# A change to a kernel

A Trainium2 kernel in raw Bass. Each change is traced through the code before it is run; then its result is given, and at the end why.

## The inputs

From the reference program:

~~~python
D_MODEL = 2048
BATCH = 1
SEQ = 512
DEPTH = 1
D_MIX = D_MODEL
NSA_HEADS = 8
NSA_KV_HEADS = 2
NSA_GROUP = NSA_HEADS // NSA_KV_HEADS
NSA_HEAD_DIM = 128
NSA_WIDTH = NSA_HEADS * NSA_HEAD_DIM
NSA_KV_WIDTH = NSA_KV_HEADS * NSA_HEAD_DIM
CMP_BLOCK = 32
CMP_STRIDE = 16
SLC_BLOCK = 64
SLC_TOP_N = 16
WINDOW = 512
SLC_QBLK = 64
WIN_QBLK = 128
RWKV_WIDTH = D_MIX - NSA_WIDTH
RWKV_HEAD_DIM = 64
RWKV_HEADS = RWKV_WIDTH // RWKV_HEAD_DIM
DECAY_LORA = 64
AAA_LORA = 64
SHIFT_COLS = 3 * RWKV_WIDTH + DECAY_LORA + AAA_LORA
NUM_BUCKETS = 32
MAX_DISTANCE = 1024
NORM_EPS = 1e-6
RWKV_GN_EPS = 64e-5
COL_Q = NSA_WIDTH
COL_KV = 6 * NSA_KV_WIDTH
COL_GATE = 3 * NSA_HEADS
COL_ZA = NSA_WIDTH
COL_ZB = RWKV_WIDTH
IN_COLS = COL_Q + COL_KV + COL_GATE + COL_ZA + SHIFT_COLS + COL_ZB
DEPTH_2 = 2
CHUNK = 64
Q_BLOCK = 128
N_MIXERS = 2
EPS = 1e-6
A_HEADS = 16
A_NOPE = 128
A_ROPE = 64
A_QK = A_NOPE + A_ROPE
A_V = 128
A_Q_LORA = 512
A_KV_LORA = 512
A_WIDTH = A_HEADS * A_V
def setup_inputs(seed=0):
    out = dict(first_inputs(seed))
    for name, value in second_inputs(seed + 1).items():
        if name != "x":
            out[name + "_2"] = value
    return out
def setup_inputs(seed=0):
    import zlib
    import numpy as np
    out = dict(_drawn_inputs(seed))
    spreads = {}
    factors = {'cmp_pos_k': 8.0,
     'rwkv_ln_b': 3.672,
     'a_norm_2': 8.0,
     'a_q_norm_2': 8.0,
     'a_kv_norm_2': 8.0,
     'a_q_gain_2': 8.0,
     'a_k_gain_2': 8.0,
     'b_norm_2': 4.89,
     'b_q_gain_2': 8.0,
     'b_k_gain_2': 8.0,
     'b_lambda_q2_2': 36.07,
     'b_lambda_k2_2': 9.693,
     'b_subln_2': 178.058,
     'b_lambda_q1_2': 2.824,
     'b_lambda_k1_2': 5.071}
    for name, (base, spread) in spreads.items():
        noise = np.random.default_rng([zlib.crc32(name.encode()), seed]).standard_normal(out[name].shape)
        drawn = base * np.exp(spread * noise) if base else spread * noise
        out[name] = __import__('jax').numpy.asarray(drawn.astype(out[name].dtype))
    for name, factor in factors.items():
        out[name] = (out[name] * factor).astype(out[name].dtype)
    return out
~~~

## The kernel

This version passes the check below. Parts that the changes do not touch are left out, as marked.

~~~python
from contextlib import ExitStack, contextmanager
import numpy as np
import concourse.bass as bass
from concourse import mybir
F32 = mybir.dt.float32
F32R = mybir.dt.float32r
I32 = mybir.dt.int32
ALU = mybir.AluOpType
ACT = mybir.ActivationFunctionType
AX = mybir.AxisListType.X
P = 128
T = 512
# ... lines 13 to 33 left out
AH, AV = 16, 128
# ... lines 35 to 37 left out
BH = 8
# ... lines 39 to 47 left out
    at, out = 0, {}
# ... lines 49 to 52 left out
def constants():
# ... lines 54 to 57 left out
        at, w = cols[name]
# ... lines 59 to 63 left out
    swap = np.zeros((P, P))
# ... lines 65 to 101 left out
        at = base
# ... lines 103 to 118 left out
def aligned(nc):
    return (nc.sbuf_base + 31) // 32 * 32
class Kernel:
    def __init__(self, nc, ctx, dram):
        self.nc, self.ctx, self.d = nc, ctx, dram
        cc, nconst = const_cols()
        at = [aligned(nc)]
# ... lines 126 to 133 left out
        self.XHT, self.XLT = ([x[:, c, :] for c in range(KT)] for x in (self.XH, self.XL))
        at.append(aligned(nc))
# ... lines 136 to 148 stand in the diff
        self.MIXD = [nc.dram_tensor(f"mixed_scratch_{x}", [KT, P, T], F32).ap() for x in ("hi", "lo")]
# ... lines 150 to 166 left out
    def sb(self, name, shape, dt=F32):
        return self.ctx.enter_context(self.nc.sbuf_tensor(name, shape, dt))
    def sem(self, name):
        if self.scoped is None:
            return self.ctx.enter_context(self.nc.semaphore(name))
        self.scoped.append(self.nc.alloc_semaphore(name=name))
# ... lines 173 to 181 left out
        at, n = self.cc[name]
# ... lines 183 to 186 left out
        at, out = 0, []
# ... lines 188 to 194 left out
def f32(ap):
    return ap.bitcast(F32)
# ... lines 197 to 203 left out
        at = 0
# ... lines 205 to 220 left out
def start(k, st, res_out):
    nc, d, B, C = k.nc, k.d, k.PSB, k.c
    _, xa, tm, dg, ra, cols = k.arena(8 * T, TB * D, 4 * T, TB * P, 2 * P, 16)
    X = xa.rearrange("p (b n) -> p b n", n=D)
    TM = [tm[:, j * T:(j + 1) * T] for j in range(4)]
# ... lines 226 to 250 left out
    with nc.Block() as block:
# ... lines 252 to 292 left out
                nc.tensor.matmul(RSB[:, b * P:(b + 1) * P], C("ones"), DG[:, b, :], start=True, stop=True).then_inc(spread, 1)
# ... lines 294 to 306 left out
        def _(act):
            A = nc.scalar.activation
            def copy(n):
                b, g = by_act[n]
                to, frm = block_of(b, g)
                act.wait_ge(turned, 4 * b + g + 1)
                A(to, frm, ACT.Copy).then_inc(a_copied, 1)
# ... lines 314 to 335 left out
        def _(dve):
# ... lines 337 to 342 left out
            def scale(c):
                if c >= 4:
                    if c % 2:
                        dve.wait_ge(low_v, c // 2 - 1)
                    else:
                        dve.wait_ge(low_p, c // 2 - 1)
                V.scalar_tensor_tensor(out=TM[c % 4], in0=k.RES[:, c, :], scalar=k.prm("pre_g", c), in1=RSB[:, :], op0=ALU.mult, op1=ALU.mult).then_inc(scaled, 1)
# ... lines 350 to 384 left out
    def add(self, w, c0, k0, nk, width=P):
# ... lines 386 to 389 left out
        self.units.append((parts, nk, sum(width for _, width in parts), self.filled[n % 4]))
# ... lines 391 to 397 left out
        _, nk, width, _ = self.units[n]
# ... lines 399 to 404 left out
        at = 0
# ... lines 406 to 408 left out
    def split_high(self, act, n):
        if n >= len(self.units):
            return
        act.wait_ge(self.s_in[n % 4], self.units[n][3])
        if n >= 4:
            self.used(act, n - 4)
        self.nc.scalar.activation(self.shaped(self.high, n), self.shaped(self.raw, n), ACT.Copy).then_inc(self.s_high, 1)
# ... lines 416 to 420 left out
    def matmuls(self, pe, n, bank, xh, xl, k0, start, stop, part=None):
        _, nk, width, _ = self.units[n]
        if part != 1:
            pe.wait_ge(self.s_low, n + 1)
        mm = self.nc.tensor.matmul
# ... lines 426 to 436 left out
        mm = self.nc.tensor.matmul
# ... lines 438 to 451 left out
        mm = self.nc.tensor.matmul
# ... lines 453 to 459 left out
    def tokens(self, pe, n, bank, blocks, xh, xl, k0, start=True, stop=True):
        _, nk, width, _ = self.units[n]
        pe.wait_ge(self.s_low, n + 1)
        mm = self.nc.tensor.matmul
# ... lines 464 to 491 left out
        for _, _, c0 in order[0:2]:
# ... lines 493 to 497 left out
class Room:
    def __init__(self, k, at):
        self.at = [0, 0, at]
        self.flat = [k.STG[:, :, :].rearrange("p a t -> p (a t)"), k.RES[:, :, :].rearrange("p a t -> p (a t)"), k.AR]
        self.size = [2 * T, KT * T, ARENA]
    def take(self, n):
        for j in range(3):
            if self.at[j] + n <= self.size[j]:
                self.at[j] += n
                return self.flat[j][:, self.at[j] - n:self.at[j]]
        assert False, (n, self.at)
    def tiles(self, n, t=T):
        return self.take(n * t).rearrange("p (a t) -> p a t", t=t)
# ... lines 511 to 514 left out
def nsa(k, st, tiles, ntile, res_out):
    nc, d = k.nc, k.d
    B, C = k.PSB, k.c
# ... lines 518 to 522 left out
    VTF = room.take(4 * TB * HD)
    VT = VTF.rearrange("p (r g b d) -> p r g b d", r=2, g=NKV, b=TB)
    FB = VTF[:, 0:T + P]
# ... lines 526 to 528 left out
    Z, EV, S = room.tiles(2), room.tiles(2), room.tiles(3)
    PTC, TM = room.take(T), room.take(T)
# ... lines 531 to 572 left out
    with nc.Block() as block:
# ... lines 574 to 758 left out
        def _(act):
# ... lines 760 to 780 left out
            def copy(n):
                br, tb = br_tb(n)
                act.wait_ge(s_tr, n + 1)
                if n % 4 == 0 and n >= NI:
                    act.wait_ge(s_pv, n // 4 - 2)
                if br == 2:
                    w = wid(n)
                    A(PTC[0:w, tb * P:(tb + 1) * P], B[2 + n % 2][0:w, 0:P], ACT.Copy).then_inc(s_pt, 1)
                else:
                    A(PT[br][:, 0:tb + 1, tb * P:(tb + 1) * P], B[2 + n % 2][:, 0:(tb + 1) * P].rearrange("p (b t) -> p b t", t=P), ACT.Copy).then_inc(s_pt, 1)
# ... lines 791 to 824 left out
        def _(dve):
# ... lines 826 to 910 left out
            def scale(n):
                h, (br, tb), w, j = n // NI, br_tb(n), wid(n), n % 3
                dve.wait_ge(s_exp, n + 1)
                TS(MX[:, 12 + j:13 + j], MX[:, 8 + j:9 + j], 1e-30, None, ALU.max).then_inc(s_sum, 1)
                dve.wait_ge(s_sum, n + 1)
                V.reciprocal(MX[:, 16 + j:17 + j], MX[:, 12 + j:13 + j]).then_inc(s_rec, 1)
                dve.wait_ge(s_rec, n + 1)
                gc = (1, 2, 0)[br] * NH + h
                TTn(MX[:, 20 + j:21 + j], MX[:, 16 + j:17 + j], G[:, tb, gc:gc + 1], ALU.mult).then_inc(s_gate, 1)
                dve.wait_ge(s_gate, n + 1)
                TS(S[:, j, 0:w], S[:, j, 0:w], MX[:, 20 + j:21 + j], None, ALU.mult).then_inc(s_p, 1)
            def output(h):
                dve.wait_ge(s_pv, 3 * h + 3)
                dve.wait_ge(evac_d, where[ZA0 + h] + 1)
                if h:
                    dve.wait_ge(s_xl, h)
                TTn(TM, B[4 + h % 2][:, :], Z[:, h % 2, :], ALU.mult).then_inc(s_out, 1)
# ... lines 928 to 961 left out
class Marks:
    def __init__(self, k, tag, **order):
        self.order = {e: {n: j + 1 for j, n in enumerate(names)} for e, names in order.items()}
        self.sem = {e: k.sem(f"{tag}_{e}") for e in order}
        self.n = {e: len(names) for e, names in order.items()}
        self.next = dict.fromkeys(order, 0)
    def wait(self, eng, i, *steps):
        for s in steps if i >= 0 else ():
            e, name = s.split(".")
            eng.wait_ge(self.sem[e], i * self.n[e] + self.order[e][name])
    def did(self, instruction, e, name):
        assert self.order[e][name] == self.next[e] % self.n[e] + 1, (e, name, self.next[e] % self.n[e])
        self.next[e] += 1
        instruction.then_inc(self.sem[e], 1)
def rwkv(k, st, tiles, first, OU):
    nc, d = k.nc, k.d
    room = Room(k, 8 * T)
    take = room.take
# ... lines 980 to 985 left out
    AR = k.STG
# ... lines 987 to 997 left out
    SQ = take(T)
# ... lines 999 to 1008 left out
    NL = len(LEVELS)
    C, B = k.c, k.PSB
    DECAY = -float(np.exp(-0.5))
    HC = NCH // 2
    heads, halves, levels = range(2), range(2), range(1, NL)
    A_, B_, K_, V_ = 1, 2, 3, 4
    N = Marks(k, "rwkvp",
              pe=["zw", "za", "ss", "rk", "tV", "tB", "tK", "tA", "bs"],
              act=["sgw", "sqk", "sga", "root", "rb", "ew", "ewi", "ewp", "am", "tokV", "tokB", "tokK", "tokA"],
              dve=["z0", "dr", "mr", "dk", "mk", "dv", "mv", "nmax", "nrec", "scan", "lp", "kn", "ba", "bt", "kp", "kt", "at", "rt", "bo", "wc", "bon"])
    G = Marks(k, "rwkvg", pe=["g0", "g1", "g2", "g3", "lm"], dve=["gb0", "gb1", "gb2", "gb3", "t0a", "tt0a", "t0b"])
    S = Marks(k, "rwkvs",
              pool=[f"lot{l}" for l in levels],
              pe=[f"{x}{h}{l}" for l in levels[:-1] for x in "xt" for h in halves] + ["uv"] + [f"{x}{h}{NL - 1}" for x in "xt" for h in halves] + ["pt0", "pt1", "gt0", "h0", "gt1", "h1", "q", "y"] + [f"s{c}" for c in range(1, NCH - 1)] + ["yf"],
              act=[f"xc{h}{l}" for l in levels for h in halves] + ["uvc", "ptc0", "ptc1"],
              dve=[f"ta{h}{l}" for l in levels for h in halves] + ["gti", "hb", "qt"] + [f"su{c}" for c in range(1, NCH - 1)])
# ... lines 1025 to 1049 left out
    def blk(b):
        return slice(b * P, (b + 1) * P)
# ... lines 1052 to 1059 left out
    with nc.Block() as block:
# ... lines 1061 to 1389 left out
        def _(act):
# ... lines 1391 to 1441 left out
            def out_squares(i):
                E.wait(act, i, "pe.cen")
                E.wait(act, i - 1, "pe.vt")
                if 1 <= i <= NPAIR - KEPT:
                    act.wait_ge(o_spill, 32 * i)
                E.did(A(SQ, B[7][:, :], ACT.Square), "act", "sqy")
                E.did(A(Y, B[7][:, :], ACT.Copy), "act", "yc")
# ... lines 1449 to 1780 left out
class Angles:
# ... lines 1782 to 1784 left out
        self.PF, self.CF, self.ANG, self.KF = t[0:4]
# ... lines 1786 to 1789 left out
        self.DM, self.COS, self.SIN = k.angles()
# ... lines 1791 to 1801 left out
        V = self.k.nc.vector
# ... lines 1803 to 1812 left out
    def turns(self, dve, shift):
        V, ANG, KF, KI = self.k.nc.vector, self.ANG, self.KF, self.KI
# ... lines 1815 to 1826 left out
    def wrap(self, dve, out):
        V, ANG, KF = self.k.nc.vector, self.ANG, self.KF
# ... lines 1829 to 1843 left out
def mixed_out(k, st, OU, angles):
    nc = k.nc
    Y = k.AR[:, 8 * T:24 * T].rearrange("p (c t) -> p c t", t=T)
    SQ, ACC = k.STG, k.AR[:, 30 * T:31 * T]
# ... lines 1848 to 1935 left out
def latent_units(st, w, wq, wkv, w_out):
    KU, QRU, QNU, VU, OU, AU = {}, {}, {}, {}, {}, {}
# ... lines 1938 to 1943 left out
    NP = AH // 2
# ... lines 1945 to 1961 left out
        QRU[i] = q_unit(i, AV, 64)
        QNU[i] = q_unit(i, 0, AV)
# ... lines 1964 to 1968 left out
def latent(k, st, units, res_out):
    nc, d = k.nc, k.d
    B, C = k.PSB, k.c
    heads, steps, halves = range(2), range(TB), range(2)
    NP = AH // 2
# ... lines 1974 to 1976 left out
    def take(n, w=0):
        o[w] += n
        assert o[w] <= ends[w], (w, o)
# ... lines 1980 to 1986 stand in the diff
    Z = [XA[:, 4:6, :], XA[:, 6:8, :]]
# ... lines 1988 to 1993 left out
    DM, COS, SIN = k.angles()
# ... lines 1995 to 2001 left out
    SQO, ACC = k.STG, KPR
    NHI = [k.XHT[c] for c in range(8)] + [k.XLT[c] for c in range(8)]
    NLO = [k.ARR[:, c, :] for c in range(KT)]
    SB, TBK, OB, FB, MB = B[0:2], B[2:4], B[4], B[5:7], B[7]
    OBK = (MB, FB[0], FB[1])
    AU, KU, QRU, QNU, VU, OU = units
# ... lines 2008 to 2016 stand in the diff
    for i in range(NP):
        st.by[KU[i]] = lambda eng, i=i: N.wait(eng, i, "pe.k1")
        st.by[QRU[i]] = lambda eng, i=i: N.wait(eng, i, "pe.qr")
        st.by[QNU[i]] = lambda eng, i=i: N.wait(eng, i, "pe.qn1")
        st.by[VU[i]] = lambda eng, i=i: V_.wait(eng, i, "pe.b")
    O = Marks(k, "mlao", pe=["v0", "v1"], dve=["o0", "o1", "lo"], act=["hi"])
    kp_q, kp_s, kp_m, kp_c, gk = (k.sem("kpe_" + x) for x in ("square", "step", "mul", "sums", "gains"))
    a_evac, a_sig, a_sq, a_sum, a_mean, a_root, a_rec, a_norm, a_hi, a_lo = (k.sem("lat_" + x) for x in (
        "evacuated", "sigmoid", "squares", "summed", "mean", "root", "recip", "normed", "hi", "lo"))
    ev_out = [k.sem(f"lat_stored{j}") for j in halves]
# ... lines 2027 to 2037 left out
    def blk(b):
        return slice(b * P, (b + 1) * P)
# ... lines 2040 to 2046 left out
    with nc.Block() as block:
# ... lines 2048 to 2121 left out
        def _(pe):
            mm = nc.tensor.matmul
# ... lines 2124 to 2130 stand in the diff
                N.did(st.features(pe, KU[i], FB[e][:, :], e * P, CH_, CL, 4), "pe", f"k{e}")
            def sums(src, at, n=1):
# ... lines 2133 to 2135 left out
            def key_sums(i, e):
                N.wait(pe, i, f"act.sk{e}")
                if e == 0:
                    N.wait(pe, i - 1, "dve.meanq")
# ... lines 2140 to 2149 left out
            def rotary(i):
                N.wait(pe, i, "dve.kr0")
# ... lines 2152 to 2164 stand in the diff
            def query_sums(i, e):
                N.wait(pe, i, f"act.sq{e}")
                last = sums(SQ[:, e, :], (2 + e) * TB)
                if e:
                    N.did(last, "pe", "qns")
            def value(i, j):
# ... lines 2171 to 2188 stand in the diff
            def turned(i, u):
                for e in heads:
# ... lines 2191 to 2241 left out
            def mean_square(c):
                pe.wait_ge(a_sq, c + 1)
                mm(SB[c // 4][:, :], C("ones"), SQ[:, c % 3, :], start=(c % 4 == 0), stop=(c % 4 == 3)).then_inc(a_sum, 1)
# ... lines 2245 to 2249 left out
            def rotary_key_swap():
                pe.wait_ge(kp_s, 1)
                mm(FB[0][:, :], C("swap"), KPR, start=True, stop=True).then_inc(kp_m, 1)
            after = {t: [lambda t=t: mean_square(t - 2)] for t in range(2, 10)}
            after.update({10: [rotary_key], 11: [rotary_key_swap], 13: [lambda: key(0, 0), lambda: key(0, 1)], 14: [lambda: key_sums(0, 0), lambda: key_sums(0, 1)],
                          15: [lambda: key_factors(0, 0), lambda: key_factors(0, 1), lambda: rotary(0), lambda: query(0, 0)],
                          16: [lambda: swap(0), lambda: query(0, 1), lambda: rotary_sums(0)], 17: [lambda: query_sums(0, 0), lambda: query_sums(0, 1)],
                          AT - 1: [lambda: scores(0, 0)]})
            first_tiles()
            for t in range(2, AT):
                tile(t)
                for f in after.get(t, ()):
                    f()
            for i in range(NP):
# ... lines 2264 to 2283 left out
                if more:
                    for e in heads:
                        key_factors(q, e)
# ... lines 2287 to 2306 stand in the diff
            out_unit(0, 0, 0)
            values(NP - 1, 1)
            for n in (1, 2):
                out_unit(n, 0, 0)
# ... lines 2311 to 2315 left out
            S.wait(pe, NP - 1, "dve.b31")
# ... lines 2317 to 2319 left out
        def _(act):
            A = nc.scalar.activation
# ... lines 2322 to 2335 stand in the diff
                N.did(A(RS[:, at:at + 2 * TB], RM[:, at:at + 2 * TB], ACT.Sqrt), "act", "root" + x)
# ... lines 2337 to 2346 left out
            def copy(i, u):
                if u == 0:
                    O.wait(act, i - 1, "pe.v1")
                if u == 2:
                    O.wait(act, i, "pe.v0")
                for e in heads:
                    R.wait(act, i, f"pe.t{u}{e}")
                    R.did(A(PT[:, e, :, blk(u % 2)], TBK[e][:, :].rearrange("p (b t) -> p b t", t=P), ACT.Copy), "act", f"c{u}{e}")
# ... lines 2355 to 2379 left out
            def split_ahead(x):
                for c in range(4 * x, 4 * x + 4):
                    act.wait_ge(a_norm, c + 1)
                    A(CH_[c], RAW[:, c, :], ACT.Copy).then_inc(a_hi, 1)
            def rotary_key_square():
                act.wait_ge(a_evac, KPE_TILE + 1)
                act.wait_ge(a_sum, 8)
                A(SQ[:, 2, :], KPR, ACT.Square).then_inc(kp_q, 1)
            def square_and_high(n):
                act.wait_ge(h_add, n + 1)
                A(k.XHT[n], k.RES[:, n, :], ACT.Copy, scale=k.prm("a_norm", n)).then_inc(h_hi, 1)
                if n >= 2:
                    act.wait_ge(h_stat, n - 1)
# ... lines 2393 to 2399 stand in the diff
                if n == 13:
                    for h in halves:
# ... lines 2402 to 2418 left out
            for i in range(NP):
# ... lines 2420 to 2436 left out
                copy(i, 1)
                value_copy(i, 1)
# ... lines 2439 to 2454 stand in the diff
            last = UT + 4 * NP + 3
            for n in range(KT):
# ... lines 2457 to 2462 left out
                A(SQO[:, n % 2, :], RT[n % 6], ACT.Square).then_inc(o_sq, 1)
# ... lines 2464 to 2469 stand in the diff
                    nc.gpsimd.tensor_copy(ACC, SQO[:, 0, :]).then_inc(o_acc, 1)
# ... lines 2471 to 2474 left out
        def _(dve):
            V = nc.vector
            TTn, STT, TS = V.tensor_tensor, V.scalar_tensor_tensor, V.tensor_scalar
            def do(name, ins):
# ... lines 2479 to 2490 stand in the diff
                do("meank", STT(out=RM[:, 0:2 * TB].rearrange("p (e b) -> p e b", e=2), in0=MB[:, 0:2 * TB].rearrange("p (e b) -> p e b", e=2), scalar=1.0 / QK, in1=kpc, op0=ALU.mult, op1=ALU.add))
            def key_diagonals(i):
                N.wait(dve, i, "act.rootk")
                do("reck", V.reciprocal(RS[:, 0:2 * TB], RS[:, 0:2 * TB]))
                N.wait(dve, i, "dve.reck")
                for e in heads:
                    r = RS[:, e * TB:(e + 1) * TB].unsqueeze(2).broadcast_to([P, TB, P])
                    do(f"dg{e}", TTn(SQ[:, e, :].rearrange("p (b t) -> p b t", t=P), C("ident").unsqueeze(1).broadcast_to([P, TB, P]), r, ALU.mult))
# ... lines 2499 to 2505 stand in the diff
                N.wait(dve, i, "pe.qr")
                S.wait(dve, i - 2, "pe.s3")
# ... lines 2508 to 2518 stand in the diff
                N.wait(dve, i, "dve.meanr")
                do("meanq", STT(out=RM[:, 2 * TB:4 * TB].rearrange("p (e b) -> p e b", e=2), in0=MB[:, 2 * TB:4 * TB].rearrange("p (e b) -> p e b", e=2), scalar=1.0 / QK, in1=RM[:, 4 * TB:6 * TB].rearrange("p (b e) -> p e b", e=2), op0=ALU.mult, op1=ALU.add))
                N.wait(dve, i, "act.rootq")
                do("recq", V.reciprocal(RS[:, 2 * TB:4 * TB], RS[:, 2 * TB:4 * TB]))
                N.wait(dve, i, "dve.recq")
                do("rq", TS(RQ[i % 2], RS[:, 2 * TB:4 * TB], QK ** -0.5, None, ALU.mult))
            def bias(i, u):
                S.wait(dve, i, f"pe.s{u}")
                N.wait(dve, i, "dve.rq")
# ... lines 2528 to 2538 left out
            def scale(i, u):
                for e in heads:
                    j = 2 * (u % 2) + e
                    x = S_[:, u % 2, e, :]
                    S.wait(dve, i, f"act.x{u}{e}")
                    R.did(V.reciprocal(MX[:, 8 + j:9 + j], MX[:, 4 + j:5 + j]), "dve", f"r{u}{e}")
                    R.wait(dve, i, f"dve.r{u}{e}")
                    R.did(TS(x, x, MX[:, 8 + j:9 + j], None, ALU.mult), "dve", f"p{u}{e}")
            def output(i, j):
                O.wait(dve, i, f"pe.v{j}")
                if j == 0:
                    dve.wait_ge(z_in[i % 2], 16 * (i // 2) + 16)
                z = Z[i % 2][:, :, half(j)]
                O.did(TTn(z, OB[:, :].rearrange("p (e q) -> p e q", e=2), z, ALU.mult), "dve", f"o{j}")
# ... lines 2553 to 2653 left out
            for i in range(NP):
# ... lines 2655 to 2678 left out
                if not more:
                    low(i - 1)
# ... lines 2681 to 2695 stand in the diff
            for n in range(KT):
# ... lines 2697 to 2719 left out
def layer3(k, st, units, carry):
    nc, d = k.nc, k.d
    B, C = k.PSB, k.c
    HALF = range(2)
    NS = 2 * TB
    XH, XL, ACC = carry
# ... lines 2726 to 2731 left out
    def take(n, w=0):
        o[w] += n
        assert o[w] <= ends[w], (w, o)
        return flat[w][:, o[w] - n:o[w]]
    def tiles(n, w=0):
        return take(n * T, w).rearrange("p (a t) -> p a t", t=T)
    QF, KF = tiles(2, 3), tiles(2, 3)
    QNH, QNL, KNH, KNL = ([k.RESR[:, 4 + 2 * n + c, :] for c in HALF] for n in range(4))
    OUTS = tiles(8, 3)
    S_ = take(4 * T, 3).rearrange("p (j c t) -> p j c t", c=2, t=T)
    TM = k.EXT[:, 0:2, :]
    DM, PT = tiles(TB), tiles(TB)
# ... lines 2744 to 2746 left out
        return x.rearrange("p (b n) -> p b n", b=2)
# ... lines 2748 to 2753 stand in the diff
    PQF, CQF = take(TB, 2), take(TB, 2)
# ... lines 2755 to 2758 left out
    PF, CF, ANG = PT[:, 2, :], PT[:, 3, :], TM[:, 0, :]
# ... lines 2760 to 2762 left out
    FB, SB, TBK, OB, MB = B[0:2], B[2:4], B[4], B[5:7], B[7]
# ... lines 2764 to 2768 left out
    p_scores, p_turned, p_values, p_osq, p_qsum, p_ksum, p_rk, p_v, p_lam, p_ot = (s("d_pe_" + x) for x in (
        "scores", "turned", "values", "out_sums", "q_sums", "k_sums", "key_factors", "v_tokens", "lambda", "out_turned"))
    v_bias, v_max, v_nmax, v_rec, v_pa, v_prob, v_evac, v_rqr, v_rqx, v_dg, v_key, v_osr, v_o, v_oz, v_lo, v_lam, v_gate, v_rs = (s("d_dve_" + x) for x in (
        "biased", "max", "scaled_max", "recips", "first", "probs", "evacuated", "q_recip", "q_factor", "diag", "keys", "out_recip", "out", "out_gated", "out_low", "lambda", "gated", "norm"))
    a_kroot, a_exp, a_pt, a_sq, a_root, a_rs, a_sig, a_os, a_oroot, a_hi, a_lam, a_oc = (s("d_act_" + x) for x in (
        "key_roots", "exps", "pt", "squares", "roots", "norm", "sigmoid", "out_squares", "out_root", "out_high", "lambda", "out_copied"))
# ... lines 2775 to 2780 stand in the diff
    def blk(b):
        return slice(b * P, (b + 1) * P)
# ... lines 2783 to 2795 left out
    with nc.Block() as block:
# ... lines 2797 to 2840 left out
        def _(pe):
# ... lines 2842 to 2865 left out
            def values(b, halves=HALF):
# ... lines 2867 to 2870 left out
                else:
                    pe.wait_ge(v_bias, NS * BH)
# ... lines 2873 to 2880 left out
            def out_sums(b):
                if b + 1 < BH:
                    pe.wait_ge(a_root, b + 2)
# ... lines 2884 to 2891 stand in the diff
                    last = mm(MB[:, :], C("ones"), TM[:, j, :], start=(j == 0), stop=(j == 1))
                last.then_inc(p_osq, 1)
            def sums(p, n, x0, done):
                pe.wait_ge(a_sq, 4 * p + 2 * n + 2)
# ... lines 2896 to 2899 left out
                for c in HALF:
                    for b in range(TB):
                        at = n * NS + c * TB + b
                        last = mm(MB[:, at:at + 1], SQ[:, c, blk(b)], C("ones", 0, 1), start=True, stop=True)
                last.then_inc(done, 1)
# ... lines 2905 to 2913 stand in the diff
                        pe.wait_ge(v_evac, evacs(p, 2 + c))
                    last = st.tokens(pe, U0 + 16 * p + 8 + u, FB[c], (2 * c, 2 * c + 1), XH, XL, 4 * u, u == 0, u == 3)
# ... lines 2916 to 2919 left out
            def row_norm():
                mm(OB[0][:, :], C("ones"), ACC, start=True, stop=True).then_inc(p_rs, 1)
# ... lines 2922 to 3012 left out
                    out_turned(n - 1)
# ... lines 3014 to 3022 stand in the diff
            def exps(a, u):
                g = nth(a, u)
                for c in HALF:
# ... lines 3026 to 3028 left out
                    Ac(x, x, ACT.Exp, scale=slope(a), bias=MX[:, 6 + j:7 + j], accum_out=MX[:, 12 + j:13 + j]).then_inc(a_exp, 1)
            def copy(a, u):
                act.wait_ge(p_turned, nth(a, u) + 1)
                if u == 0 and a:
                    act.wait_ge(p_values, 2 * a)
                if a == 0 and u == 0:
                    act.wait_ge(pos_s, NPOS)
                Ac(PTH[:, :, blk(u)], TBK[:, :].rearrange("p (b t) -> p b t", t=P), ACT.Copy).then_inc(a_pt, 1)
            def square(p, i):
# ... lines 3038 to 3041 left out
                        act.wait_ge(v_key, 2 * (p - 1) + c + 1)
# ... lines 3043 to 3048 stand in the diff
                for c in HALF:
                    act.wait_ge(v_evac, evacs(p, c))
                    Ac(QNH[c], QF[:, c, :], ACT.Copy).then_inc(a_qhi, 1)
            def key_high(p):
                if p:
                    act.wait_ge(p_scores, NS * p)
                for c in HALF:
                    act.wait_ge(v_key, 2 * p + c + 1)
                    Ac(KNH[c], KF[:, c, :], ACT.Copy).then_inc(a_khi, 1)
            def root(p):
# ... lines 3059 to 3061 left out
                Ac(RQM[:, 0:NS], MB[:, 0:NS], ACT.Sqrt, scale=1.0 / HD, bias=LM[:, 6:7]).then_inc(a_root, 1)
# ... lines 3063 to 3070 left out
            def out_squares(b, halves=HALF):
                for j in halves:
                    act.wait_ge(p_values, 2 * b + j + 1)
                    if b:
                        act.wait_ge(v_lo, 2 * b)
                    Ac(TM[:, j, :], ob(b)[j][:, :], ACT.Square).then_inc(a_os, 1)
# ... lines 3077 to 3098 left out
            for p in range(BH):
# ... lines 3100 to 3127 left out
                st.split_high(act, m + 8)
                if a >= 0:
# ... lines 3130 to 3135 stand in the diff
                    high(b)
                if a >= 0:
# ... lines 3138 to 3184 left out
        def _(dve):
# ... lines 3186 to 3197 left out
            def distances():
                npos = [0]
                def do(ins):
                    npos[0] += 1
                    ins.then_inc(pos_s, 1)
                    dve.wait_ge(pos_s, npos[0])
# ... lines 3204 to 3303 left out
            def output(b):
                dve.wait_ge(a_oroot, b + 1)
                V.reciprocal(RS, RS).then_inc(v_osr, 1)
                dve.wait_ge(v_osr, b + 1)
                dve.wait_ge(v_gate, 2 * b + 2)
                for j in HALF:
                    STT(out=TM[:, j, :], in0=ob(b)[j][:, :], scalar=k.prm("subln", j), in1=RS, op0=ALU.mult, op1=ALU.mult).then_inc(v_o, 1)
                for j in HALF:
                    dve.wait_ge(v_o, 2 * b + j + 1)
                    STT(out=TM[:, j, :], in0=TM[:, j, :], scalar=1.0 - LAM_INIT, in1=Z[b % 2][:, j, :], op0=ALU.mult, op1=ALU.mult).then_inc(v_oz, 1)
            def low(b):
                for j in HALF:
                    dve.wait_ge(a_hi, 2 * b + j + 1)
                    if b >= BH - 2:
                        TTn(XL[2 * b + j], TM[:, j, :], f32(XH[2 * b + j]), ALU.subtract).then_inc(v_lo, 1)
                    else:
                        TTn(r32(HL[:, 2 + j, :]), TM[:, j, :], HL[:, j, :], ALU.subtract).then_inc(v_lo, 1)
            def out_evac(n):
                st.used(dve, OU[n, 1])
                dve.wait_ge(rt_in[n % 4], 16 * (n // 4) + 16)
                if n >= 2:
# ... lines 3325 to 3330 stand in the diff
                if p:
# ... lines 3332 to 3430 left out
def layers(k, dram, stop):
    st = Stream(k, "w")
    tiles, first = layer1_tiles(st, dram["w_in"][0, :, :])
# ... lines 3434 to 3456 left out
def kernel(**inputs):
# ... lines 3458 to 3463 left out
    dram = {n: nc.dram_tensor(n, a.shape, mybir.dt.from_np(a.dtype), kind="ExternalInput").ap() for n, a in arrays.items()}
    dram["out"] = nc.dram_tensor("out", (1, T, D), F32, kind="ExternalOutput").ap()
# ... lines 3466 to 3468 left out
~~~

## The check

Each version is built for the chip and then run in the instruction-level simulator with its race detector on. The run must end, and the outputs must be finite and agree with the reference within bounds. A version can fail by a data race, a semaphore race, a deadlock, NaN or inf, wrong values, a read of memory that it has not written, or a refusal by the build. The simulator fills memory that was never written with NaN and refuses most reads of bytes that still belong to an earlier tile. The race detector takes semaphore waits and drains, with what follows from them, as order. Queue order serves between TensorE's matmuls and transposes, except in the row-tile case below; on another engine it does not order a compute instruction's write after an earlier compute instruction's read, whatever the distance. It also counts as data races, when nothing orders them, two engines on one PSUM bank and 32-partition quadrant, reads included; two matmuls from different row tiles of one tiling mode into one bank and quadrant; and two Pool instructions in which different Q7 cores both read or both write the same 16 partitions, the cores being counted from each operand's start partition. A wait on an engine's compute instruction covers its earlier compute instructions. Most reads of SBUF or PSUM bytes last written under another tensor's name are refused, padding included.

## Change 1, to the kernel above

~~~diff
--- before.py
+++ after.py
@@ -136,13 +136,17 @@
         self.C = self.sb("C", [P, nconst])
         self.CR = nc.alloc_sbuf_tensor_at("CR", [P, 3, T], F32R, offset=at[3] + 4 * cc["bones"][0])
         self.PRM = self.sb("PRM", [P, 2 * P])
+        at.append(aligned(nc))
         self.STG = self.sb("STG", [P, 2, T])
+        self.STGR = nc.alloc_sbuf_tensor_at("STGR", [P, 2, T], F32R, offset=at[4])
         at = aligned(nc)
         self.AR = self.sb("AR", [P, ARENA])
         self.ARR = nc.alloc_sbuf_tensor_at("ARR", [P, KT, T], F32R, offset=at + 4 * 8 * T)
+        self.SQR = nc.alloc_sbuf_tensor_at("SQR", [P, 2, T], F32R, offset=at + 4 * 24 * T)
         at = aligned(nc)
         self.EXT = self.sb("EXT", [P, EXTRA, T])
         self.EXTR = nc.alloc_sbuf_tensor_at("EXTR", [P, EXTRA, T], F32R, offset=at)
+        self.ONESR = self.sb("ONESR", [P, P], F32R)
         self.PSB = [ctx.enter_context(nc.psum_tensor(f"PS{i}", [P, T], F32)) for i in range(8)]
         self.PROJ = nc.dram_tensor("proj_scratch", [NPROJ, P, T], F32).ap()
         self.RESD = nc.dram_tensor("residual_scratch", [KT, P, T], F32).ap()
@@ -1980,7 +1984,11 @@
         return k.AR[:, o[w] - n:o[w]]
     def tiles(n, w=0):
         return take(n * T, w).rearrange("p (a t) -> p a t", t=T)
-    KN, QN = ([tiles(2) for _ in halves] for _ in range(2))
+    KNH, KNL, QNH = ([k.EXTR[:, 2 * n + j, :] for j in halves] for n in range(3))
+    QNL = [k.ARR[:, j, :] for j in halves]
+    take(2 * T)
+    KF = tiles(2)
+    take(4 * T)
     QRG, KR, SQ, SWS = tiles(2), tiles(2), tiles(3), take(T)
     XA, XB = (x[:, 0:8, :] for x in (k.XHF, k.XLF))
     S_ = XA[:, 0:4, :].rearrange("p (j e) t -> p j e t", j=2)
@@ -2008,9 +2016,11 @@
     AT = 25
     UT = KU[1]
     N = Marks(k, "mlap",
-              pe=["k0", "k1", "kn", "rk0", "rk1", "qr", "qn0", "sw", "qn1", "qrs", "qns"],
-              act=["sk0", "sk1", "rootk", "sqr", "sq0", "sq1", "rootq"],
-              dve=["ck0", "ck1", "meank", "reck", "dg0", "dg1", "kg0", "kr0", "kg1", "kr1", "qg", "cq0", "sws", "qc", "qa", "cq1", "meanr", "meanq", "recq", "rq"])
+              pe=["k0", "k1", "kn", "rk0", "rk1", "qr", "qn0", "qn1", "qrs", "qns"],
+              act=["sk0", "sk1", "rootk", "kh0", "kh1", "sqr", "sq0", "sq1", "rootq"],
+              pool=["kl0", "kl1"],
+              dve=["ck0", "ck1", "meank", "reck", "dg0", "dg1", "kg0", "kr0", "kg1", "kr1", "qg", "cqh0", "cq0", "cqh1", "cq1", "meanr", "meanq", "recq", "rq"])
+    W = Marks(k, "mlar", pe=["sw"], dve=["sws", "qc", "qa"])
     V_ = Marks(k, "mlav", pe=["a", "b"], act=["a", "b"])
     S = Marks(k, "mlas", pe=[f"s{u}" for u in steps], dve=[f"{x}{u}{e}" for u in steps for e in heads for x in "bm"], act=[f"x{u}{e}" for u in steps for e in heads])
     R = Marks(k, "mlat", dve=[f"{x}{u}{e}" for u in steps for e in heads for x in "rp"], pe=[f"t{u}{e}" for u in steps for e in heads], act=[f"c{u}{e}" for u in steps for e in heads])
@@ -2124,7 +2134,10 @@
             ident = C("ident")
             def key(i, e):
                 if i:
-                    N.wait(pe, i - 1, ("dve.sws", "dve.cq1")[e])
+                    if e:
+                        N.wait(pe, i - 1, "dve.cq1", "act.sq1")
+                    else:
+                        W.wait(pe, i - 1, "dve.sws")
                 else:
                     pe.wait_ge(kp_s, 4)
                     pe.wait_ge(a_lo, 8)
@@ -2152,13 +2165,13 @@
                 N.did(st.features(pe, QRU[i], FB[0][:, :], 0, CH_, CL, 0), "pe", "qr")
             def query(i, e):
                 if e:
-                    N.wait(pe, i, "dve.cq0")
+                    N.wait(pe, i, "dve.cq0", "act.sq0")
                 else:
                     N.wait(pe, i, "dve.kr1")
                 N.did(st.features(pe, QNU[i], FB[1][:, :], e * P, CH_, CL, 0), "pe", f"qn{e}")
             def swap(i):
                 N.wait(pe, i, "dve.qg", "act.sqr")
-                N.did(mm(FB[0][:, :], C("swap"), QRG[:, i % 2, :], start=True, stop=True), "pe", "sw")
+                W.did(mm(FB[0][:, :], C("swap"), QRG[:, i % 2, :], start=True, stop=True), "pe", "sw")
             def rotary_sums(i):
                 N.wait(pe, i, "act.sqr")
                 N.did(sums(SQ[:, 2, :], 4 * TB, 2), "pe", "qrs")
@@ -2171,18 +2184,24 @@
                 if i + 1 < NP:
                     N.wait(pe, i + 1, f"dve.ck{j}")
                 else:
-                    N.wait(pe, i, ("dve.sws", "dve.cq1")[j])
+                    if j:
+                        N.wait(pe, i, "dve.cq1", "act.sq1")
+                    else:
+                        W.wait(pe, i, "dve.sws")
                 V_.did(st.tokens(pe, VU[i], FB[j], (2 * j, 2 * j + 1), CH_, CL, 4), "pe", "ab"[j])
             def scores(i, u):
                 if u == 0:
                     if i == 0:
                         pe.wait_ge(a_mean, 2)
-                    N.wait(pe, i, "dve.cq1", "dve.qa", "dve.kr1")
+                    N.wait(pe, i, "dve.cq1", "pool.kl1")
+                    W.wait(pe, i, "dve.qa")
                     S.wait(pe, i - 1, "dve.b31")
                 else:
                     S.wait(pe, i, f"dve.b{u - 1}1")
                 for e in heads:
-                    mm(SB[e][:, :], QN[i % 2][:, e, blk(u)], KN[i % 2][:, e, :], start=True, stop=False)
+                    mm(SB[e][:, :], QNH[e][:, blk(u)], KNH[e], start=True, stop=False)
+                    mm(SB[e][:, :], QNH[e][:, blk(u)], KNL[e], start=False, stop=False)
+                    mm(SB[e][:, :], QNL[e][:, blk(u)], KNH[e], start=False, stop=False)
                 for e in heads:
                     last = mm(SB[e][:, :], QRG[rows(e), i % 2, blk(u)], KR[rows(e), i % 2, :], start=False, stop=True)
                 S.did(last, "pe", f"s{u}")
@@ -2287,20 +2306,19 @@
                 scores(i, 3)
                 if more:
                     rotary(q)
+                    query(q, 0)
+                    swap(q)
                 else:
                     out_unit(1, 1)
                 values(i, 0)
-                if more:
-                    query(q, 0)
                 turned(i, 2)
                 if more:
-                    swap(q)
                     query(q, 1)
-                    rotary_sums(q)
                 else:
                     out_unit(2, 1)
                 turned(i, 3)
                 if more:
+                    rotary_sums(q)
                     query_sums(q, 0)
                     scores(q, 0)
                     query_sums(q, 1)
@@ -2322,14 +2340,18 @@
             def key_square(i, e):
                 N.wait(act, i, f"dve.ck{e}")
                 N.wait(act, i - 1, "pe.qns")
-                N.did(A(SQ[:, e, :], KN[i % 2][:, e, :], ACT.Square), "act", f"sk{e}")
+                N.did(A(SQ[:, e, :], KF[:, e, :], ACT.Square), "act", f"sk{e}")
             def rotary_square(i):
                 N.wait(act, i, "dve.qg")
                 N.wait(act, i - 1, "pe.qrs")
                 N.did(A(SQ[:, 2, :], FB[0][:, :], ACT.Square), "act", "sqr")
             def query_square(i, e):
                 N.wait(act, i, f"dve.cq{e}", f"pe.rk{e}")
-                N.did(A(SQ[:, e, :], QN[i % 2][:, e, :], ACT.Square), "act", f"sq{e}")
+                N.did(A(SQ[:, e, :], FB[1][:, :], ACT.Square), "act", f"sq{e}")
+            def key_high(i, e):
+                N.wait(act, i, f"dve.kg{e}")
+                S.wait(act, i - 1, "pe.s3")
+                N.did(A(KNH[e], KF[:, e, :], ACT.Copy), "act", f"kh{e}")
             def root(i, x):
                 at = 0 if x == "k" else 2 * TB
                 N.wait(act, i, "dve.mean" + x)
@@ -2393,7 +2415,7 @@
                 A(GT[:, n % 2, :], k.RES[:, n, :], ACT.Square).then_inc(h_sq, 1)
             after = {6: [lambda: mean_root(0)], 7: [lambda: split_ahead(0)], 10: [rotary_key_square, lambda: mean_root(1)], 11: [lambda: split_ahead(1)],
                      13: [lambda: key_square(0, 0), lambda: key_square(0, 1), lambda: st.split_high(act, KU[0] + 3)], 14: [lambda: root(0, "k")],
-                     15: [lambda: st.split_high(act, QRU[0] + 3), lambda: rotary_square(0), lambda: query_square(0, 0), lambda: st.split_high(act, QNU[0] + 3)],
+                     15: [lambda: st.split_high(act, QRU[0] + 3), lambda: key_high(0, 0), lambda: key_high(0, 1), lambda: rotary_square(0), lambda: query_square(0, 0), lambda: st.split_high(act, QNU[0] + 3)],
                      16: [lambda: query_square(0, 1)], 17: [lambda: root(0, "q")]}
             for n in range(KT):
                 square_and_high(n)
@@ -2439,16 +2461,18 @@
                 st.split_high(act, UT + 4 * i + 5)
                 if not more:
                     high(i - 1)
+                if more:
+                    key_high(q, 0)
+                    key_high(q, 1)
+                    rotary_square(q)
                 exps(i, 3)
-                if more:
-                    rotary_square(q)
-                copy(i, 2)
                 if more:
                     query_square(q, 0)
                 st.split_high(act, UT + 4 * i + 6)
+                copy(i, 2)
+                copy(i, 3)
                 if more:
                     query_square(q, 1)
-                copy(i, 3)
                 if more:
                     root(q, "q")
             high(NP - 1)
@@ -2464,6 +2488,12 @@
                 A(NHI[n], RT[n % 6], ACT.Copy, scale=k.prm("b_norm", n)).then_inc(o_hi, 1)
         @block.gpsimd
         def _(pool):
+            Pt = nc.gpsimd.tensor_tensor
+            for i in range(NP):
+                for e in heads:
+                    N.wait(pool, i, f"act.kh{e}")
+                    S.wait(pool, i - 1, "pe.s3")
+                    N.did(Pt(KNL[e], KF[:, e, :], f32(KNH[e]), ALU.subtract), "pool", f"kl{e}")
             for n in range(KT):
                 pool.wait_ge(o_sq, n + 1)
                 if n == 0:
@@ -2479,12 +2509,14 @@
                 N.did(ins, "dve", name)
             def key_copy(i, e):
                 N.wait(dve, i, f"pe.k{e}")
-                S.wait(dve, i - 2, "pe.s3")
-                do(f"ck{e}", V.tensor_copy(KN[i % 2][:, e, :], FB[e][:, :]))
+                N.wait(dve, i - 1, f"pool.kl{e}")
+                do(f"ck{e}", V.tensor_copy(KF[:, e, :], FB[e][:, :]))
             def query_copy(i, e):
                 N.wait(dve, i, f"pe.qn{e}")
-                S.wait(dve, i - 2, "pe.s3")
-                do(f"cq{e}", V.tensor_copy(QN[i % 2][:, e, :], FB[1][:, :]))
+                S.wait(dve, i - 1, "pe.s3")
+                do(f"cqh{e}", V.tensor_copy(QNH[e], FB[1][:, :]))
+                N.wait(dve, i, f"dve.cqh{e}")
+                do(f"cq{e}", TTn(QNL[e], FB[1][:, :], f32(QNH[e]), ALU.subtract))
             def key_means(i):
                 N.wait(dve, i, "pe.kn")
                 kpc = KPC.unsqueeze(1).broadcast_to([P, 2, TB])
@@ -2499,7 +2531,7 @@
             def keys(i):
                 for e in heads:
                     N.wait(dve, i, f"pe.rk{e}")
-                    x = KN[i % 2][:, e, :]
+                    x = KF[:, e, :]
                     do(f"kg{e}", STT(out=x, in0=x, scalar=GK, in1=FB[e][:, :], op0=ALU.mult, op1=ALU.mult))
                     do(f"kr{e}", TTn(KR[rows(e), i % 2, :], KPR[rows(e), :], FB[e][rows(e), :], ALU.mult))
             def rotary_gain(i):
@@ -2508,11 +2540,11 @@
                 do("qg", TS(QRG[:, i % 2, :], FB[0][:, :], k.prm("q_gain", 1), None, ALU.mult))
             def rotary_turn(i):
                 x = QRG[:, i % 2, :]
-                N.wait(dve, i, "pe.sw")
-                do("sws", TTn(SWS, FB[0][:, :], SIN, ALU.mult))
-                do("qc", TTn(x, x, COS, ALU.mult))
-                N.wait(dve, i, "dve.qc")
-                do("qa", TTn(x, x, SWS, ALU.add))
+                W.wait(dve, i, "pe.sw")
+                W.did(TTn(SWS, FB[0][:, :], SIN, ALU.mult), "dve", "sws")
+                W.did(TTn(x, x, COS, ALU.mult), "dve", "qc")
+                W.wait(dve, i, "dve.qc")
+                W.did(TTn(x, x, SWS, ALU.add), "dve", "qa")
             def query_factors(i):
                 N.wait(dve, i, "pe.qns")
                 do("meanr", TS(RM[:, 4 * TB:6 * TB], MB[:, 4 * TB:6 * TB], 1.0 / QK, EPS, ALU.mult, ALU.add))
@@ -2681,15 +2713,17 @@
                 bias(i, 3)
                 if more:
                     rotary_gain(q)
-                output(i, 0)
                 if more:
                     query_copy(q, 0)
                     rotary_turn(q)
+                    scale(i, 3)
+                output(i, 0)
                 st.split_low(dve, UT + 4 * i + 6)
-                scale(i, 3)
                 if more:
                     query_copy(q, 1)
                     query_factors(q)
+                else:
+                    scale(i, 3)
             output(NP - 1, 1)
             low(NP - 1)
             last = UT + 4 * NP + 3
@@ -2748,6 +2782,7 @@
     VTH = [[values_of(k.XL[:, 12 + 2 * j + c, :]) for c in HALF] for j in HALF]
     VTL = [[values_of(x) for x in pair] for pair in ((k.CR[:, 0, :], k.CR[:, 1, :]), (k.CR[:, 2, :], k.EXTR[:, 6, :]))]
     SQ, HL = tiles(2, 2), tiles(4, 2)
+    SQH, SQL, TMH, TML = k.STGR, k.SQR, k.EXTR[:, 1, :], k.EXTR[:, 0, :]
     RB, RS = ACC, k.AR[:, 31 * T:32 * T]
     o[2], ends[2] = 32 * T, ARENA
     RQM, RQ, MX, LM = take(16, 2), [take(8, 2), take(8, 2)], take(36, 2), take(8, 2)
@@ -2775,6 +2810,8 @@
     o_spill, x_back, rt_in = s("d_out_spilled"), [s(f"d_x_back{j}") for j in range(3)], [s(f"d_res_in{j}") for j in range(4)]
     o_done = [s(f"d_out_stored{j}") for j in HALF]
     p_rs, g_os = s("d_pe_norm"), s("d_pool_out_squares")
+    v_ones = s("d_dve_ones")
+    a_sqhi, g_sqlo, g_ohi, g_olo = s("d_act_squares_high"), s("d_pool_squares_low"), s("d_pool_out_squares_high"), s("d_pool_out_squares_low")
     a_qhi, a_khi, v_qlo, v_klo, v_ptl, v_vhi = (s("d_" + x) for x in ("q_high", "k_high", "q_low", "k_low", "probs_low", "values_high"))
     for p in range(BH):
         st.by[U0 + 16 * p + 11] = lambda eng, p=p: eng.wait_ge(p_v, 2 * p + 2)
@@ -2884,8 +2921,9 @@
                 else:
                     pe.wait_ge(a_oroot, b)
                 if b < BH - 2:
-                    pe.wait_ge(g_os, b + 1)
-                    mm(MB[:, :], C("ones"), TM[:, 0, :], start=True, stop=True).then_inc(p_osq, 1)
+                    pe.wait_ge(g_olo, b + 1)
+                    mm(MB[:, :], k.ONESR[:, :], TMH, start=True, stop=False)
+                    mm(MB[:, :], k.ONESR[:, :], TML, start=False, stop=True).then_inc(p_osq, 1)
                     return
                 pe.wait_ge(a_os, 2 * b + 2)
                 for j in HALF:
@@ -2905,9 +2943,12 @@
             def key_factors(p):
                 if p >= 2:
                     pe.wait_ge(v_o, 2 * (p - 1))
+                if p == 0:
+                    pe.wait_ge(v_ones, 1)
                 for c in HALF:
-                    pe.wait_ge(a_sq, 4 * p + 2 + c + 1)
-                    mm(OB[c][:, :], C("ones"), SQ[:, c, :], start=True, stop=True).then_inc(p_rk, 1)
+                    pe.wait_ge(g_sqlo, 2 * p + c + 1)
+                    mm(OB[c][:, :], k.ONESR[:, :], SQH[:, c, :], start=True, stop=False)
+                    mm(OB[c][:, :], k.ONESR[:, :], SQL[:, c, :], start=False, stop=True).then_inc(p_rk, 1)
             def value_unit(p, u):
                 for c in HALF:
                     if u == 0:
@@ -3014,9 +3055,20 @@
             out_turned(KT - 1)
         @block.gpsimd
         def _(pool):
-            for b in range(BH - 2):
+            Pt = nc.gpsimd.tensor_tensor
+            def out_squares(b):
                 pool.wait_ge(a_os, 2 * b + 2)
-                nc.gpsimd.tensor_tensor(TM[:, 0, :], TM[:, 0, :], TM[:, 1, :], ALU.add).then_inc(g_os, 1)
+                Pt(TM[:, 0, :], TM[:, 0, :], TM[:, 1, :], ALU.add).then_inc(g_os, 1)
+                pool.wait_ge(g_os, b + 1)
+                nc.gpsimd.tensor_copy(TMH, TM[:, 0, :]).then_inc(g_ohi, 1)
+                pool.wait_ge(g_ohi, b + 1)
+                Pt(TML, TM[:, 0, :], f32(TMH), ALU.subtract).then_inc(g_olo, 1)
+            for p in range(BH):
+                if p >= 2:
+                    out_squares(p - 2)
+                for c in HALF:
+                    pool.wait_ge(a_sqhi, 2 * p + c + 1)
+                    Pt(SQL[:, c, :], SQ[:, c, :], f32(SQH[:, c, :]), ALU.subtract).then_inc(g_sqlo, 1)
         @block.scalar
         def _(act):
             Ac = nc.scalar.activation
@@ -3043,6 +3095,11 @@
                 else:
                     act.wait_ge(p_qsum, p + 1)
                 Ac(SQ[:, c, :], (QF, KF)[i // 2][:, c, :], ACT.Square).then_inc(a_sq, 1)
+            def square_high(p, c):
+                act.wait_ge(a_sq, 4 * p + 2 + c + 1)
+                if p:
+                    act.wait_ge(v_gate, 2 * p)
+                Ac(SQH[:, c, :], SQ[:, c, :], ACT.Copy).then_inc(a_sqhi, 1)
             def query_high(p):
                 if p:
                     act.wait_ge(p_scores, NS * p)
@@ -3130,6 +3187,8 @@
                     exps(a, 2)
                 for i in (2, 3):
                     square(p, i)
+                for c in HALF:
+                    square_high(p, c)
                 st.split_high(act, m + 9)
                 st.split_high(act, m + 10)
                 if b >= 0:
@@ -3325,6 +3384,7 @@
                     dve.wait_ge(p_ot, n - 1)
                 TTn(OT[n % 2], OUB[n % NFIRST][:, :], RT[n % 4], ALU.add).then_inc(v_evac, 1)
             row_norm()
+            V.tensor_copy(k.ONESR[:, :], C("ones")).then_inc(v_ones, 1)
             for p in range(BH):
                 a, b, m = p - 1, p - 2, U0 + 16 * p + 3
                 st.split_low(dve, m)
~~~

### Trace

1. Hunks in order.
- Constructor: STGR (F32R) aliases STG at `at[4]`; SQR aliases AR columns 24T..26T; ONESR is a new 512-byte-per-partition tensor.
- Latent buffers: KNH, KNL, QNH in EXTR 0..5; QNL in ARR 0..1; KF is single-buffered.
- Marks: N loses sw, sws, qc, qa and gains kh, kl, cqh; W is new.
- PE: waits of key, query, value and scores; swap's mark moves to W; three F32R products replace one; loop order moves.
- ACT: key_high; query_square reads FB[1]; loop order moves.
- Pool: KNL.
- DVE: copies, W marks, scale(i,3) moved.
- layer3: SQH, SQL, TMH, TML, five semaphores, F32R sums, a Pool loop, square_high, and a ones copy.

2. Does `at[4]` name STG? CR uses `at[3]` for C, and the append just before C is the last earlier one, so the new append is index 4. It stands after PRM and directly before `self.sb("STG"`. The offset matches. EXT's `at` is taken before EXT, so ONESR after it moves neither alias. Growth is small and the total is not printed.

3. Marks order. `did` asserts the order.
- PE in the loop: key, key, key_sums, key_factors, rotary (qr), query 0, query 1, rotary_sums, query_sums. This is k0, k1, kn, rk0, rk1, qr, qn0, qn1, qrs, qns. The prologue (15, 16, 17) gives the same.
- ACT: sk, rootk, then kh0, kh1, sqr, sq0, sq1, rootq in both places.
- DVE: qg, cqh0, cq0, cqh1, cq1, meanr. rotary_turn now counts on W, so it may sit anywhere; W gives sw, then sws, qc, qa.
The assertion holds.

4. FB[1] now has two readers, DVE and ACT. Can they meet? query_square waits `dve.cq{e}`, the second DVE read, so ACT starts afterwards. The next writers are query(i,1), waiting `"dve.cq0", "act.sq0"`; key(i+1,1), waiting `"dve.cq1", "act.sq1"`; and the last value, with the same pair. For i+1<NP value waits ck1 of i+1, which follows key(i+1,1). FB[0]: swap waits qg and sqr; key and value wait W sws. Closed.

5. Single buffers. KNH(q): key_high waits kg and S pe.s3 of q-1, the last reader. KNL: Pool waits kh and the same s3. KF: key_copy(q) waits kl of q-1, which followed kh, so ACT and Pool have both read it. QNH and QNL: query_copy waits s3 of i-1; the subtraction waits its own cqh. scores waits cq1 (covering kr1 earlier on DVE), kl1 (which follows kh1) and W qa. Operands: DVE reads one PSUM and one SBUF tensor; Pool touches SBUF only. Names stay EXTR, ARR and AR for each writer and reader. The row-tiled part still puts each head in its own bank.

6. Is the space free? `take(2*T)`, KF 2T and `take(4*T)` total the old 8T, so QRG onward do not move. QNL is the skipped part if window 0 starts at 8T; the start is left out. Other latent users of EXT 0..5, if there are any, would be in left-out lines.

7. Deadlock in the loop, i middle, q=i+1. PE: scores(i,3), qr, qn0, swap, values(i,0), turned 2, qn1, turned 3. ACT: key_high, sqr, exps 3, sq0, split +6, copy 2, copy 3, sq1. DVE: bias 3, qg, cq0, rotary_turn, scale 3, output 0, split_low, cq1.
- key_high needs keys(q), which precede bias(i,3) by mark order, since qg directly follows bias.
- swap needs qg and sqr; neither needs exps 3.
- rotary_turn needs swap; scale 3 then needs exps 3, which ACT reaches after sqr.
- split +6 now precedes copy 2. It waits for qr, which PE issues before values(i,0) and turned 2. turned 2 needs earlier copies, not copy 2.
- copy 2 needs v0 and t2; turned 3 needs copy 2 and scale 3.
No cycle.
Last trip: split +6 waits for out_unit(1,1), which PE issues before turned 2; DVE keeps output, split_low, scale. Also free.

8. layer3 squares. SQL may share bytes with SQ: SQ 2T plus HL 4T fits 24T..30T below ACC. Then Pool subtracts in place. Who else reads those bytes? The query sums do, but square(p,2..3) waits `p_qsum`. sums with n=1 would race; its call is not printed, and root reads only `MB[:, 0:NS]`, the query half. The next square, square(p+1), waits v_key of p, which rests on p_rk and so on g_sqlo. SQH(p+1) follows p_qsum p+2, which is later on PE than key_factors(p). Closed as far as printed.

9. `v_gate, 2 * p` in square_high asks for gate p-1. Could DVE emit it only after keys(p)? The deciding lines are left out, and nothing printed makes a cycle.

10. TMH and TML alias TM 1 and TM 0. Pool adds into TM 0 and waits g_os; copies into TM 1, whose old value is consumed, and waits g_ohi; then subtracts TMH from TM 0 into its own place. Reads go by the name that wrote last: TM as EXT, TMH as EXTR. output(b) writes TM only after a_oroot, which follows p_osq. Heads 6 and 7 keep the plain path; the Pool loop gives b=0..5, as PE waits.

11. Pool order: out_squares(p-2) comes before sqlo(p). It needs a_os of p-2. ACT's high(p-2) stands shortly after square_high and needs the output, so its squares and root lie before square(p,2..3). No cycle.

12. ONESR: DVE writes it once; the first reader waits `v_ones, 1`, and later readers follow on PE. Values: high plus low keeps more than one F32R product would.

13. Riskiest is the SQL write over SQ, closed by p_qsum, a_sqhi and v_key. What remains is unseen layout. The forecast is a pass.

Verdict before the run: it passes the check (chance of passing: 72 in 100).

### Result

The version passed the check. It also gave the right result on a Trainium2 chip.

## Why change 1 passed

A near version failed with a data race:

~~~text
PsumBankConflict: PSUM bank conflict (core 0): Activation READ(PS6) and the earlier DVE READ(PS6) both use PSUM bank 6, partitions 0-31, and nothing orders them: the earlier instruction is DVE instruction #1601 and engine Activation is only synchronized with DVE instructions through #1600.
Prior Instruction I-21857 : DVE TensorCopy wait:S[mlap_pe]>=7 out=[dt.float32r@EXTR_56_set+2048:[[3584, 128], [1, 512]]] in=[dt.float32@PS6_set:[[512, 128], [1, 512]]]  update:S[mlap_dve]++1
[cut]
~~~

From that version to this one (the hunks that bear on the fault; 6 others are left out):

~~~diff
--- before.py
+++ after.py
@@ -2348,5 +2347,5 @@
                 N.did(A(SQ[:, 2, :], FB[0][:, :], ACT.Square), "act", "sqr")
             def query_square(i, e):
-                N.wait(act, i, f"pe.qn{e}", f"pe.rk{e}")
+                N.wait(act, i, f"dve.cq{e}", f"pe.rk{e}")
                 N.did(A(SQ[:, e, :], FB[1][:, :], ACT.Square), "act", f"sq{e}")
             def key_high(i, e):
~~~

The change could most easily have broken in `query_square`. It used to read the query from SBUF. It now reads the bank itself, `A(SQ[:, e, :], FB[1][:, :], ACT.Square)`, while DVE reads the same bank twice, for `cqh{e}` and `cq{e}`. `FB` is `B[5:7]`, so `FB[1]` is PS6.

The line that keeps it right is `N.wait(act, i, f"dve.cq{e}", f"pe.rk{e}")`. `cq{e}` is the later DVE read, so ACT starts after both. PE overwrites the bank only after both engines, as in `"dve.cq0", "act.sq0"`.

The near version waited for `pe.qn{e}` there, which orders ACT after the matmul but not after DVE. Its message names the DVE side: a TensorCopy out of PS6 waiting `S[mlap_pe]>=7`, and `qn0` is the seventh PE mark. Its output offset of 2048 elements is slot 4 of EXTR, `QNH[0]`. So this is `cqh0` of pair 0, and the ACT read is likely `query_square(0, 0)`.

The deciding rule, that two engines' reads of one bank and quadrant conflict when nothing orders them, is in the message. The Trainium skill's PSUM page agrees: ScalarE and VectorE reads on one bank and quadrant raised the error on trn2 and mostly returned wrong data. The near version on a chip: not run.

The trace in hindsight. The forecast was right. Step 4 decided it: it asked whether the two readers of `FB[1]` can meet and closed that with `dve.cq{e}`, "the second DVE read". 

Step 13 called the SQL write over SQ the riskiest access. That overlap rests on an unprinted window start, while the near run failed at the place step 4 had closed.

Steps 6, 8 and 9 rested on left-out lines, and step 7 partly on the unprinted body of `used`, which `split_high` calls, and on unprinted waits of `turned`. The pass settles, for the simulator, that no deadlock or race follows from them. The right result on the chip is a separate run.

To carry over. When an engine's operand moves from an SBUF copy to the PSUM bank the copy came from, check that something orders it against the other engine's reads of that bank, and not only after the matmul that filled it, since two engines' reads of one bank and quadrant that nothing orders also conflict.
